# A change to a kernel

A Trainium2 kernel in Tile. Each change is traced through the code before it is run; then its result is given, and at the end why.

## The inputs

From the reference program:

~~~python
D_MODEL = 1024
BATCH = 1
SEQ = 512
DEPTH = 2
CHUNK = 64
QBLOCK = 128
HEAD_DIM = 64
HEADS_A = 8
HEADS_B = 8
WIDTH_A = HEADS_A * HEAD_DIM
WIDTH_B = HEADS_B * HEAD_DIM
D_MIX = WIDTH_A + WIDTH_B
IDX_HEADS = 8
IDX_DIM = 64
TOPK_MAX = 256
N_BUCKETS = 32
MAX_DISTANCE = 128
ALPHA = (2.0 * DEPTH) ** 0.25
DN_BETA = (8.0 * DEPTH) ** -0.25
LN_EPS = 1e-5
SPLIT_SIZES = (WIDTH_A, WIDTH_A, WIDTH_A, WIDTH_A,
               WIDTH_B, WIDTH_B, WIDTH_B, WIDTH_B,
               IDX_HEADS * IDX_DIM, IDX_DIM, IDX_HEADS)
N_IN = int(sum(SPLIT_SIZES))
SPLIT_POINTS = tuple(int(v) for v in np.cumsum(SPLIT_SIZES)[:-1])
V_COLS = ((2 * WIDTH_A, 3 * WIDTH_A), (4 * WIDTH_A + 2 * WIDTH_B, 4 * WIDTH_A + 3 * WIDTH_B))
kernel_name = "hybrid_stickbreak_dsa_deepnorm"
_drawn_inputs = setup_inputs
def setup_inputs(seed: int = 0) -> dict:
    key = jax.random.key(seed)
    k_x, k_in, k_out, k_g, k_b, k_rb = jax.random.split(key, 6)
    x = jax.random.normal(k_x, (BATCH, SEQ, D_MODEL), jnp.float32)
    col_scale = np.ones((N_IN,), np.float32)
    for lo, hi in V_COLS:
        col_scale[lo:hi] = DN_BETA
    w_in = (jax.random.normal(k_in, (DEPTH, D_MODEL, N_IN), jnp.float32)
            * (D_MODEL ** -0.5) * jnp.asarray(col_scale))
    w_out = jax.random.normal(k_out, (DEPTH, D_MIX, D_MODEL), jnp.float32) * (D_MIX ** -0.5) * DN_BETA
    ln_g = 1.0 + 0.02 * jax.random.normal(k_g, (DEPTH, D_MODEL), jnp.float32)
    ln_b = 0.02 * jax.random.normal(k_b, (DEPTH, D_MODEL), jnp.float32)
    rel_bias = 0.5 * jax.random.normal(k_rb, (N_BUCKETS, HEADS_B), jnp.float32)
    return {"x": x, "w_in": w_in, "w_out": w_out, "ln_g": ln_g, "ln_b": ln_b,
            "rel_bias": rel_bias}
def setup_inputs(seed=0):
    import zlib
    import numpy as np
    out = dict(_drawn_inputs(seed))
    spreads = {}
    factors = {'rel_bias': 6.778}
    for name, (base, spread) in spreads.items():
        noise = np.random.default_rng([zlib.crc32(name.encode()), seed]).standard_normal(out[name].shape)
        drawn = base * np.exp(spread * noise) if base else spread * noise
        out[name] = __import__('jax').numpy.asarray(drawn.astype(out[name].dtype))
    for name, factor in factors.items():
        out[name] = (out[name] * factor).astype(out[name].dtype)
    return out
~~~

## The kernel

This version passes the check below.

~~~python
import math
from contextlib import ExitStack
import numpy as np
import concourse.bass as bass
import concourse.tile as tile
from concourse import mybir
from concourse._compat import with_exitstack
from concourse.masks import make_identity
F32 = mybir.dt.float32
F32R = mybir.dt.float32r
BF16 = mybir.dt.bfloat16
AF = mybir.ActivationFunctionType
ALU = mybir.AluOpType
P = 128
D = 1024
S = 512
DEPTH = 2
KC = D // P
NTB = S // P
HD = 64
W256 = 256
TOPK = 128
IDX_HEADS = 8
N_BUCKETS = 32
MAX_DISTANCE = 128
ALPHA = (2.0 * DEPTH) ** 0.25
LN_EPS = 1e-5
SCALE = 1.0 / math.sqrt(HD)
NREL = 640
MASKED = -1.0e30
INADMISSIBLE = -1.0e38
TAKEN = -3.0e38
COL = {
    "A": {"q": 0, "k": 512, "v": 1024, "g": 1536},
    "B": {"q": 2048, "k": 2560, "v": 3072, "g": 3584},
}
GROUPS = [("A", 0), ("A", 1), ("B", 0), ("B", 1)]
def fills(l):
    f = [("I", 1, "q", 11), ("A", 0, "k", 17), ("A", 0, "q", 23)]
    f += [("A", 0, "v", 27), ("A", 1, "g", 30), ("B", 0, "g", 33)] if l == 0 else [("A", 1, "g", 28), ("B", 0, "g", 32)]
    f += [("A", 1, "k", 36), ("A", 1, "q", 39), ("A", 1, "v", 43), ("A", 0, "g", 47), ("B", 1, "g", 49), ("B", 0, "k", 52), ("B", 0, "q", 55)]
    f += [("B", 0, "v", 61), ("B", 1, "k", 66), ("B", 1, "q", 70), ("B", 1, "v", 77)]
    return [(u[:3], u[3]) for u in f]
UNITS = [("I", 0, "q")] + [u for u, _ in fills(0)]
SLOTS = 24 + 64
WEIGHT = (1.0, 1.0, 1.0, 1.0)
FRAC = (0.25, 0.5)
GATE_EXP = 8
P1 = (78, 82, 86, 90)
SPLITS = (76, 78, 81, 85)
SPLIT6 = 84
PREP = (77, 86)
RATE = 1.65
def unit_col(u):
    kind, i, c = u
    return (4096 if kind == "I" else COL[kind][c]) + i * W256
def t5_bucket(rel):
    half = N_BUCKETS // 2
    max_exact = half // 2
    ret = np.where(rel > 0, half, 0)
    n = np.abs(rel)
    edges = [8, 12, 16, 23, 32, 46, 64, 91]
    large = max_exact - 1 + sum((n >= e).astype(np.int64) for e in edges)
    return ret + np.where(n < max_exact, n, large)
@with_exitstack
def tile_hybrid(ctx: ExitStack, tc: tile.TileContext, xt, x, w_in, w_ki, w_out, ln_g, ln_b, rel_bias, onehot, out, depth=DEPTH):
    nc = tc.nc
    V, A, G, T = nc.vector, nc.scalar, nc.gpsimd, nc.tensor
    const = ctx.enter_context(tc.tile_pool(name="const", bufs=1))
    big = ctx.enter_context(tc.tile_pool(name="big", bufs=1))
    wp = ctx.enter_context(tc.tile_pool(name="wp", bufs=4))
    qp = ctx.enter_context(tc.tile_pool(name="qp", bufs=3))
    kp = ctx.enter_context(tc.tile_pool(name="kp", bufs=3))
    vp = ctx.enter_context(tc.tile_pool(name="vp", bufs=2))
    gp = ctx.enter_context(tc.tile_pool(name="gp", bufs=3))
    wk = ctx.enter_context(tc.tile_pool(name="wk", bufs=3))
    tp = ctx.enter_context(tc.tile_pool(name="tp", bufs=2))
    sm = ctx.enter_context(tc.tile_pool(name="sm", bufs=4))
    PS = bass.MemoryType.PSUM
    ppj = ctx.enter_context(tc.tile_pool(name="ppj", bufs=3, space=PS))
    pz = ctx.enter_context(tc.tile_pool(name="pz", bufs=2, space=PS))
    ptr = ctx.enter_context(tc.tile_pool(name="ptr", bufs=2, space=PS))
    po = ctx.enter_context(tc.tile_pool(name="po", bufs=1, space=PS))
    dp = ctx.enter_context(tc.tile_pool(name="dp", bufs=1, space=bass.MemoryType.DRAM))
    ctx.enter_context(tc.manual_schedule(engines={mybir.EngineType.PE, mybir.EngineType.Activation, mybir.EngineType.DVE, mybir.EngineType.Pool}))
    XH = big.tile([P, NTB, KC, P], F32R, name="XH")
    XL = big.tile([P, NTB, KC, P], F32R, name="XL")
    XN = big.tile([P, NTB, D], F32, name="XN")
    M = big.tile([P, 8, S], F32, name="M")
    AT = [[big.tile([P, 13 * P], F32R, name=f"AT{i}{j}") for j in range(2)] for i in range(2)]
    OM = [big.tile([P, S + 1], F32, name=f"OM{i}") for i in range(2)]
    mask = [const.tile([P, P * (b + 1)], BF16, name=f"mask{b}") for b in range(NTB)]
    ident = const.tile([P, P], F32, name="ident")
    identb = const.tile([P, P], BF16, name="identb")
    mhalf = const.tile([P, 1], F32, name="mhalf")
    f_dram = dp.tile([8, NREL], F32, name="f_dram")
    def at_block(t, sb, q0, nq):
        o = sb * 384 + q0 * P
        return t[:, o : o + nq * P]
    def constants():
        make_identity(nc, ident)
        V.tensor_copy(identb, ident)
        V.memset(mask[0], 0.0)
        V.memset(mask[0][0:64, 64:P], MASKED)
        V.memset(mhalf, -0.5)
        for t in OM:
            V.memset(t[:, S : S + 1], 1.0)
        for i in range(2):
            for j in range(2):
                V.memset(at_block(AT[i][j], 3, 2, 1).bitcast(F32), 0.0)
    def split(hi, lo, src, lo_engine=V):
        A.activation(hi, src, AF.Copy)
        lo_engine.tensor_tensor(lo, src, hi, ALU.subtract)
    def twin(dst, src):
        nc.sync.dma_start(dst.bitcast(F32), src.bitcast(F32))
    class Stream:
        def __init__(self, specs):
            self.specs, self.raw, self.done = specs, {}, {}
            self.loaded = self.ready = self.want = 0
        def load(self, upto, pieces=1):
            while self.loaded <= min(upto, self.ready + 1, len(self.specs) - 1):
                i = self.loaded
                src, n = self.specs[i]
                raw = wp.tile([P, 1024], F32, tag="raw", name=f"raw{i}", bufs=2)
                for j in range(pieces):
                    c = slice(j * n // pieces, (j + 1) * n // pieces)
                    nc.sync.dma_start(raw[:, c], src[:, c])
                self.raw[i] = raw
                self.loaded += 1
        def prep(self, upto, lo_engine=G):
            while self.ready <= min(upto, len(self.specs) - 1):
                i = self.ready
                n = self.specs[i][1]
                self.load(i)
                raw = self.raw.pop(i)
                hi = wp.tile([P, 1024], F32R, tag="whi", name=f"whi{i}")
                lo = wp.tile([P, 1024], F32R, tag="wlo", name=f"wlo{i}")
                A.activation(hi[:, :n], raw[:, :n], AF.Copy)
                for c in (slice(0, n // 2), slice(n // 2, n)):
                    lo_engine.tensor_tensor(lo[:, c], raw[:, c], hi[:, c], ALU.subtract)
                self.done[i] = (hi, lo)
                self.ready += 1
                self.load(i + 2)
        def get(self, i, ahead=2):
            self.prep(i)
            self.want = i + ahead
            return self.done[i]
        def prep_ahead(self):
            self.prep(self.want)
    def units(l):
        u = [u for u, _ in fills(l)]
        return ["ki", ("I", 0, "q")] + u if l == 0 else [("A", 0, "v"), "ki", ("I", 0, "q")] + u
    specs, index = [], {}
    for l in range(depth):
        for unit in units(l):
            index[l, unit] = len(specs)
            if unit == "ki":
                specs.append((w_ki[l], 8 * 72))
            else:
                specs += [(w_in[l, UNITS.index(unit), c], 1024) for c in range(2)]
        index[l, "o"] = len(specs)
        specs += [(w_out[l, half, mt], 1024) for half in range(2) for mt in range(4)]
    stream = Stream(specs)
    later = []
    def flush():
        while later:
            later.pop(0)()
    def run(gen):
        for _ in gen:
            flush()
            stream.prep_ahead()
        flush()
    def mm3(o, w, kc, first, last):
        o = o.rearrange("p (a b) -> p a b", b=P)
        T.matmul(o, w[0], XH[:, :, kc, :], start=first, stop=False)
        T.matmul(o, w[0], XL[:, :, kc, :], start=False, stop=False)
        T.matmul(o, w[1], XH[:, :, kc, :], start=False, stop=last)
    def project_t(l, unit, evac):
        n = 72 if unit == "ki" else P
        for c in range(1 if unit == "ki" else 2):
            w = stream.get(index[l, unit] + c)
            acc = ppj.tile([P, S], F32, tag="pj", name="pj")[:n]
            for kc in range(KC):
                mm3(acc, [t[:, kc * n : (kc + 1) * n] for t in w], kc, kc == 0, kc == KC - 1)
                if kc == KC - 1:
                    later.append(lambda c=c, acc=acc: evac(c, acc))
                yield 648
    def project_v(l, unit, vt):
        i = index[l, unit]
        stream.prep(i + 1)
        w = [stream.done[i + h] for h in range(2)]
        vv = vt.rearrange("p t (a r) -> p t a r", r=256)
        for tb in range(NTB):
            if tb:
                stream.want = i + min(tb + 1, 3)
            acc = ppj.tile([P, S], F32, tag="pj", name="pjv")[:, :W256]
            for kc in range(KC):
                whi, wlo = (t[:, (kc % 4) * W256 : (kc % 4 + 1) * W256] for t in w[kc // 4])
                T.matmul(acc, XH[:, tb, kc, :], whi, start=kc == 0, stop=False)
                T.matmul(acc, XL[:, tb, kc, :], whi, start=False, stop=False)
                T.matmul(acc, XH[:, tb, kc, :], wlo, start=False, stop=kc == KC - 1)
                if kc == KC - 1:
                    later.append(lambda tb=tb, acc=acc: evac_v(vv, tb, acc))
                yield 324
    def evac_v(vv, tb, p):
        src = p.rearrange("p (a r d) -> p a r d", r=2, d=HD)
        hi = [vv[:, tb, :, 192 * r : 192 * r + HD] for r in range(2)]
        for r in range(2):
            A.activation(hi[r], src[:, :, r, :], AF.Copy)
        for r in range(2):
            V.tensor_tensor(vv[:, tb, :, HD + HD * r : 2 * HD + HD * r], src[:, :, r, :], hi[r], ALU.subtract)
    def evac_q(tiles, c, p):
        q = qp.tile([P, 2, S], F32R, tag="q", name="q")
        tiles[c] = q
        A.activation(q[0:64, 0, :], p[0:64], AF.Copy)
        A.activation(q[64:128, 1, :], p[64:128], AF.Copy)
        V.tensor_tensor(q[64:128, 0, :], p[0:64], q[0:64, 0, :], ALU.subtract)
        V.tensor_tensor(q[0:64, 1, :], p[64:128], q[64:128, 1, :], ALU.subtract)
    def evac_k(tiles, c, p):
        k = kp.tile([P, 4, S], F32R, tag="k", name="k")
        tiles[c] = k
        A.activation(k[0:64, 0, :], p[0:64], AF.Copy)
        A.activation(k[64:128, 2, :], p[64:128], AF.Copy)
        V.tensor_tensor(k[0:64, 1, :], p[0:64], k[0:64, 0, :], ALU.subtract)
        V.tensor_tensor(k[64:128, 3, :], p[64:128], k[64:128, 2, :], ALU.subtract)
        twin(k[64:128, 0:2, :], k[0:64, 0:2, :])
        twin(k[0:64, 2:4, :], k[64:128, 2:4, :])
    def load_x(kc, n):
        raw = XN.rearrange("p a b -> p (a b)")[:, kc * S : (kc + n) * S]
        nc.sync.dma_start(raw, xt[:, kc * S : (kc + n) * S])
    def split_x(kc):
        src = XN.rearrange("p a b -> p (a b)")[:, kc * S : (kc + 1) * S].rearrange("p (a b) -> p a b", b=P)
        split(XH[:, :, kc, :], XL[:, :, kc, :], src)
    def first_units(evac_ki, evac_qi):
        done = []
        raws = kp.tile([P, 4, S], F32, tag="k", name="raws").rearrange("p a b -> p (a b)")
        raws = [vp.tile([P, NTB, 4 * P], F32, tag="v", name="raw0").rearrange("p a b -> p (a b)"), raws[:, :1024], raws[:, 1024:]]
        for i in range(3):
            done.append(tuple(wp.tile([P, 1024], F32R, tag=tag, name=f"{tag}{i}") for tag in ("whi", "wlo")))
        bias["oh"] = kp.tile([P, 4, S], F32, tag="k", name="oh").rearrange("p a b -> p (a b)")
        accs = [ppj.tile([P, S], F32, tag="pj", name="pj") for _ in range(2)]
        warm = tp.tile([P, S], F32, tag="t", name="warm").bitcast(BF16)
        V.memset(warm[:, :S], 0.0)
        idle = po.tile([P, S], F32, tag="o", name="idle")
        for _ in range(9):
            T.matmul(idle, warm[:, :P], warm[:, :S], start=True, stop=True)
        accs.append(po.tile([P, S], F32, tag="o", name="pjo"))
        cuts = [0, 1, 2, 4, 6, 8]
        for a, b in zip(cuts, cuts[1:]):
            load_x(a, b - a)
            for i in range(3):
                n = specs[i][1] // 8
                nc.sync.dma_start(raws[i][:, a * n : b * n], specs[i][0][:, a * n : b * n])
        stream.loaded = stream.ready = 3
        stream.load(4)
        for a, b in zip(cuts, cuts[1:]):
            for kc in range(a, b):
                split_x(kc)
                if kc == a:
                    for i in range(3):
                        n = specs[i][1] // 8
                        c = slice(a * n, b * n)
                        split(done[i][0][:, c], done[i][1][:, c], raws[i][:, c], lo_engine=G)
                for i in range(3):
                    n = specs[i][1] // 8
                    mm3(accs[i][:n], [t[:, kc * n : (kc + 1) * n] for t in done[i]], kc, kc == 0, kc == KC - 1)
            if a == 0:
                constants()
            if b == 6:
                stream.prep(3, V)
        for i in range(3):
            stream.done[i] = done[i]
        evac_ki(0, accs[0][:72])
        for c in range(2):
            evac_qi(c, accs[c + 1])
        stream.prep(4)
    bias = {}
    def load_bias_table():
        oh = bias["oh"]
        nc.sync.dma_start(oh[:N_BUCKETS, :NREL], onehot)
        nc.sync.dma_start(oh[:N_BUCKETS, NREL : NREL + 8], rel_bias)
    def make_bias_table(second):
        oh = bias["oh"]
        f_sb = oh[:8, 1024 : 1024 + NREL]
        c = slice(512, NREL) if second else slice(0, 512)
        n = c.stop - c.start
        pf = po.tile([P, S], F32, tag="o", name="pf")
        T.matmul(pf[:8, :n], oh[:N_BUCKETS, NREL : NREL + 8], oh[:N_BUCKETS, c], start=True, stop=True)
        A.activation(f_sb[:, c], pf[:8, :n], AF.Copy, scale=1.0 / SCALE)
        if second:
            nc.sync.dma_start(f_dram, f_sb)
    def load_residual():
        for tb in range(NTB):
            nc.sync.dma_start(XN[:, tb], x[tb * P : (tb + 1) * P, :])
    def qk(q, slot, k, ks, qb, n):
        lhs = q[:, slot, qb * P : (qb + 1) * P]
        return (lhs, k[:, ks, :n]), (lhs, k[:, ks + 1, :n])
    class Block:
        def __init__(self, qb):
            self.qb, self.n = qb, P * (qb + 1)
        def product(self, q, slot, k, ks, mask=None, cols=None, spare=False):
            nn = max(self.n, 256)
            self.z = ptr.tile([P, S], F32, tag="tr", name="z") if spare else pz.tile([P, S], F32, tag="z", name="z")
            (a, b), (c, d) = qk(q, slot, k, ks, self.qb, nn)
            T.matmul(self.z[:, :nn], a, b, start=True, stop=False)
            if mask is not None:
                T.matmul(self.z[:, cols], identb, mask, start=False, stop=False, skip_group_check=True)
            T.matmul(self.z[:, :nn], c, d, start=False, stop=True)
        def transpose(self):
            self.tr = ptr.tile([P, S], F32, tag="tr", name="tr")
            for sb in range(self.qb + 1):
                T.transpose(self.tr[:, sb * P : (sb + 1) * P], self.p[:, sb * P : (sb + 1) * P], ident)
        def blocks(self, t):
            b = t[:, self.qb * P : self.qb * P + P]
            return bass.AP(tensor=b.tensor, offset=b.offset, ap=[list(b.ap[0]), [384, self.qb + 1], [1, P]])
        def evacuate(self, at):
            self.src = self.tr[:, : self.n].rearrange("p (s c) -> p s c", c=P)
            A.activation(self.blocks(at[0]), self.src, AF.Copy)
        def evacuate_lo(self, at):
            V.tensor_tensor(self.blocks(at[1]), self.src, self.blocks(at[0]), ALU.subtract)
    turn = {"om": 0, "at": 0}
    def layer(l):
        last_layer = l == depth - 1
        st = {}
        QKV = {}
        absw = sm.tile([P, NTB, 8], F32, tag="absw", name="absw", bufs=1)
        sgn = sm.tile([P, NTB, 8], F32, tag="sgn", name="sgn", bufs=1)
        scores = [None]
        made = set()
        def evac_ki(c, p):
            st["ki"] = ki = kp.tile([P, 4, S], F32R, tag="k", name="ki")
            st["wt"] = tp.tile([P, S], F32, tag="t", name="wt")
            V.tensor_copy(st["wt"][64:72], p[64:72])
            A.activation(ki[0:64, 0, :], p[0:64], AF.Copy)
            V.tensor_tensor(ki[0:64, 1, :], p[0:64], ki[0:64, 0, :], ALU.subtract)
            twin(ki[64:128, 0:2, :], ki[0:64, 0:2, :])
        def head_weights():
            wt = st.pop("wt")
            tw = ptr.tile([P, S], F32, tag="tr", name="tw")
            for tb in range(NTB):
                T.transpose(tw[:, tb * 8 : (tb + 1) * 8], wt[64:72, tb * P : (tb + 1) * P], ident[64:72, 64:72])
            tv = tw[:, : NTB * 8].rearrange("p (a b) -> p a b", b=8)
            V.tensor_scalar(sgn, tv, 0.0, 2.0, ALU.is_ge, ALU.mult)
            V.tensor_scalar(sgn, sgn, -1.0, None, ALU.add)
            V.tensor_tensor(absw, tv, sgn, ALU.mult)
        def gate(pair, p):
            s = tp.tile([P, S], F32, tag="t", name="sig")
            if pair < GATE_EXP:
                A.activation(s, p, AF.Sigmoid)
            else:
                A.activation(s, p, AF.Exp, scale=-1.0)
                V.tensor_scalar(s, s, 1.0, None, ALU.add)
                V.reciprocal(s, s)
            mixed = [("o", pair, h) in made for h in range(2)]
            rows = [slice(0, P)] if mixed[0] == mixed[1] else [slice(0, HD), slice(HD, P)]
            for r, m in zip(rows, mixed):
                if m:
                    V.tensor_tensor(s[r], p[r], s[r], ALU.mult)
                    G.tensor_tensor(M[r, pair, :], M[r, pair, :], s[r], ALU.mult)
                else:
                    V.tensor_tensor(M[r, pair, :], p[r], s[r], ALU.mult)
            made.add(("g", pair))
        def mix(pair, s, o, engine=G):
            hi, lo = (slice(0, 64), slice(64, 128)) if s == 0 else (slice(64, 128), slice(0, 64))
            t = tp.tile([P, S], F32, tag="t", name="mixt")
            A.activation(t[hi], o[lo], AF.Copy)
            if ("g", pair) in made:
                V.tensor_tensor(t[hi], o[hi], t[hi], ALU.add)
                engine.tensor_tensor(M[hi, pair, :], M[hi, pair, :], t[hi], ALU.mult)
            else:
                V.tensor_tensor(M[hi, pair, :], o[hi], t[hi], ALU.add)
            made.add(("o", pair, s))
        def mix_split(pairs, tbs, lo_engine=G):
            src = M[:, pairs, tbs.start * P : tbs.stop * P].rearrange("p m (a b) -> p m a b", b=P)
            hi, lo = (t[:, tbs, pairs, :].rearrange("p a m b -> p m a b") for t in (XH, XL))
            split(hi, lo, src, lo_engine=lo_engine)
        def project(unit):
            kind, i, c = unit
            g = (kind, i)
            if c == "v":
                QKV[unit] = vp.tile([P, NTB, 4 * P], F32R, tag="v", name="vt")
                return project_v(l, unit, QKV[unit])
            if c == "g":
                return project_t(l, unit, lambda j, p: gate(2 * GROUPS.index(g) + j, p))
            QKV[unit] = [None, None]
            evac = evac_q if c == "q" else evac_k
            return project_t(l, unit, lambda j, p: evac(QKV[unit], j, p))
        class Index(Block):
            def __init__(self, h, qb):
                super().__init__(qb)
                self.h = h
            def stage0(self):
                q = QKV["I", self.h // 4, "q"][self.h % 4 // 2]
                self.product(q, self.h % 2, st["ki"], 0, spare=(3 * self.h + self.qb) % 2 == 0)
            def stage1(self):
                self.r = wk.tile([P, S], F32, tag="w", name="relu")
                A.activation(self.r[:, : self.n], self.z[:, : self.n], AF.Relu, scale=absw[:, self.qb, self.h : self.h + 1])
            def stage2(self):
                qb, h, n = self.qb, self.h, self.n
                if h == 0:
                    if qb == 1:
                        for b in range(1, NTB):
                            scores.append(gp.tile([P, S], F32, tag="g", name=f"scores{b}")[:, : P * (b + 1)])
                    V.tensor_scalar(scores[qb], self.r[:, :n], sgn[:, qb, h : h + 1], None, ALU.mult)
                else:
                    V.scalar_tensor_tensor(scores[qb], self.r[:, :n], sgn[:, qb, h : h + 1], scores[qb], op0=ALU.mult, op1=ALU.add)
                if h == IDX_HEADS - 1:
                    V.memset(scores[qb][0:64, n - 64 : n], INADMISSIBLE)
        class Head:
            def __init__(self, kind, i, hh):
                self.kind, self.i, self.hh = kind, i, hh
                self.pair, self.s = 2 * GROUPS.index((kind, i)) + hh // 2, hh % 2
                self.at = AT[turn["at"] % 2]
                turn["at"] += 1
            def operands(self):
                q, k = (QKV[self.kind, self.i, c][self.hh // 2] for c in "qk")
                return q, self.s, k, 2 * self.s
            def load(self):
                h = 4 * self.i + self.hh
                self.g = gp.tile([P, S], F32, tag="g", name="gbias")
                base = f_dram[h : h + 1, 0:S]
                nc.sync.dma_start(self.g, bass.AP(tensor=base.tensor, offset=base.offset, ap=[[1, P], [1, S]]))
                self.mn, self.sums, self.rec = (sm.tile([P, NTB], F32, tag=t, name=t) for t in ("mn", "sums", "rec"))
            def values(self):
                vt = QKV[self.kind, self.i, "v"]
                self.o = po.tile([P, S], F32, tag="o", name="o")
                for n, (sb, q0, j) in enumerate((sb, q0, j) for sb, q0 in ((0, 0), (1, 1), (2, 2), (3, 2)) for j in range(2)):
                    T.matmul(self.o[:, q0 * P :], vt[:, sb, self.hh * P : (self.hh + 1) * P], at_block(self.at[j], sb, q0, NTB - q0), start=n == 0, stop=n == 7)
        class Stick(Block):
            def __init__(self, head, qb):
                super().__init__(qb)
                self.head = head
            def stage0(self):
                self.product(*self.head.operands())
            def stage1(self):
                n = self.n
                self.om = OM[turn["om"] % 2]
                turn["om"] += 1
                self.p = wk.tile([P, S], F32, tag="w", name="be")
                A.activation(self.om[:, S - n : S], self.z[:, :n], AF.Sigmoid, scale=-SCALE)
                A.activation(self.p[:, :n], self.z[:, :n], AF.Sigmoid, scale=SCALE)
                for t, fill in ((self.om[:, S - P : S], 1.0), (self.p[:, n - P : n], 0.0)):
                    G.affine_select(out=t, in_=t, compare_op=ALU.is_gt, fill=fill, base=0, pattern=[[-1, P]], channel_multiplier=1)
            def stage2(self):
                n = self.n
                rev = self.om[:, S - n : S][:, ::-1]
                V.tensor_tensor_scan(rev, rev, rev, 1.0, ALU.mult, ALU.min)
                V.tensor_tensor(self.p[:, :n], self.p[:, :n], self.om[:, S + 1 - n : S + 1], ALU.mult)
        class Soft(Block):
            def __init__(self, head, qb):
                super().__init__(qb)
                self.head = head
            def stage0(self):
                if self.qb == 0:
                    self.head.load()
                self.product(*self.head.operands(), mask=mask[self.qb], cols=slice(0, self.n))
            def stage1(self):
                h, n, b = self.head, self.n, slice(self.qb, self.qb + 1)
                self.p = wk.tile([P, S], F32, tag="w", name="p")
                p = self.p[:, :n]
                V.tensor_tensor_reduce(out=p, in0=self.z[:, :n], in1=h.g[:, :n][:, ::-1], scale=-SCALE, scalar=3.0e38, op0=ALU.add, op1=ALU.min, accum_out=h.mn[:, b])
            def stage1b(self):
                h, b = self.head, slice(self.qb, self.qb + 1)
                p = self.p[:, : self.n]
                A.activation(p, p, AF.Exp, bias=h.mn[:, b], scale=-1.0, accum_out=h.sums[:, b])
            def stage2(self):
                h, b = self.head, slice(self.qb, self.qb + 1)
                p = self.p[:, : self.n]
                V.reciprocal(h.rec[:, b], h.sums[:, b])
                V.tensor_scalar(p, p, h.rec[:, b], None, ALU.mult)
        tasks = [Index(h, qb) for h in range(IDX_HEADS) for qb in range(1, NTB)]
        for kind, i in GROUPS:
            for hh in range(4):
                head = Head(kind, i, hh)
                tasks += [(Stick if kind == "A" else Soft)(head, qb) for qb in range(NTB)]
        def p1(tb, mts=range(3)):
            def add(acc):
                r = residual(tb, 0)
                V.scalar_tensor_tensor(r, r, ALPHA, acc, op0=ALU.mult, op1=ALU.add)
            return out_project(0, mts, tb, add)
        def residual(tb, half):
            return XN[:, tb, half * S : (half + 1) * S]
        def out_project(half, mts, tb, evac):
            acc = ppj.tile([P, S], F32, tag="pj", name="pjo")
            n = 0
            for mt in mts:
                w = stream.done[index[l, "o"] + 4 * half + mt]
                for j in range(2):
                    m = 2 * mt + j
                    whi, wlo = (t[:, j * S : (j + 1) * S] for t in w)
                    T.matmul(acc, XH[:, tb, m, :], whi, start=n == 0, stop=False)
                    T.matmul(acc, XL[:, tb, m, :], whi, start=False, stop=False)
                    n += 1
                    T.matmul(acc, XH[:, tb, m, :], wlo, start=False, stop=n == 2 * len(mts))
                    if n == 2 * len(mts):
                        later.append(lambda: evac(acc))
                    yield 648
        queue, total = [], 0
        pins = [(0, 7 * 648)]
        for unit, by in fills(l):
            total += 16 * 648
            queue.append(lambda unit=unit: project(unit))
            pins.append((by, total))
        pins.append((P1[0], total))
        for tb, by in enumerate(P1[1:]):
            total += 6 * 648
            queue.append(lambda tb=tb: p1(tb))
            pins.append((by, total))
        def warp(s):
            if s < 24:
                return s
            a = int(s) // 4 * 4
            f = s - a
            return a + sum(w * min(1.0, max(0.0, f - i)) for i, w in enumerate(WEIGHT))
        def target(s):
            s = warp(s)
            for (a, ca), (b, cb) in zip(pins, pins[1:]):
                if s <= b:
                    return ca + (cb - ca) * max(0.0, (s - a) / max(b - a, 1e-9))
            return total
        st["done"] = 0
        st["gen"] = None
        def fill(s):
            while st["done"] < target(s) - 300:
                if st["gen"] is None:
                    if not queue:
                        return
                    st["gen"] = queue.pop(0)()
                step = next(st["gen"], None)
                if step is None:
                    st["gen"] = None
                else:
                    st["done"] += step
        rounds = [qb for _ in range(TOPK // 8) for qb in range(1, NTB)]
        def topk_rounds(s):
            n = 48 - len(rounds)
            for _ in range(min(int(RATE * (warp(s + 1) - 25)) - n, len(rounds))):
                qb = rounds.pop(0)
                m8 = sm.tile([P, 8], F32, tag=f"m8{qb}", name="m8", bufs=2)
                V.max(m8, scores[qb])
                V.match_replace(scores[qb], m8, scores[qb], TAKEN)
                if not rounds:
                    for b in range(1, NTB):
                        V.tensor_scalar(mask[b], scores[b], -2.0e38, MASKED, ALU.is_gt, ALU.mult)
        if l:
            QKV["A", 0, "v"] = nxt["v"]
        qi = [None, None]
        QKV["I", 0, "q"] = qi
        if l == 0:
            first_units(evac_ki, lambda c, p: evac_q(qi, c, p))
        else:
            run(project_t(l, "ki", evac_ki))
            run(project(("I", 0, "q")))
        fill(0)
        head_weights()
        def at(t):
            return tasks[t] if 0 <= t < len(tasks) else None
        for s in range(SLOTS + 3):
            done, old = at(s - 3), at(s - 2)
            done = done if isinstance(done, (Stick, Soft)) and done.qb == NTB - 1 else None
            old = old if isinstance(old, (Stick, Soft)) else None
            if at(s):
                tasks[s].stage0()
            if at(s - 1):
                tasks[s - 1].stage2()
            if at(s):
                tasks[s].stage1()
            flush()
            fill(s + FRAC[0])
            if old:
                old.transpose()
                old.evacuate(old.head.at)
            if isinstance(at(s), Soft):
                tasks[s].stage1b()
            if old:
                old.evacuate_lo(old.head.at)
            if s in SPLITS:
                tb = SPLITS.index(s)
                mix_split(slice(0, 6), slice(tb, tb + 1))
            if s == SPLIT6:
                mix_split(slice(6, 7), slice(0, NTB))
            if 25 <= s:
                topk_rounds(s)
            fill(s + FRAC[1])
            if done:
                done.head.values()
                last = s == SLOTS + 2
                mix(done.head.pair, done.head.s, done.head.o, V if last else G)
            fill(s + 1)
            stream.prep_ahead()
            if l == 0 and s == 1:
                load_residual()
                load_bias_table()
            if l == 0 and s in (6, 9):
                make_bias_table(s == 9)
            if s == 72:
                gb = kp.tile([P, 2, D], F32, tag="k", name="gb")
                for j, t in enumerate((ln_g, ln_b)):
                    row = t[l : l + 1, :]
                    nc.sync.dma_start(gb[:, j, :], bass.AP(tensor=row.tensor, offset=row.offset, ap=[[0, P], [1, D]]))
            if s == PREP[0]:
                stream.prep(index[l, "o"] + 2)
            if s == PREP[1]:
                stream.prep(index[l, "o"] + 3)
        run(st["gen"] or ())
        assert not queue
        o0 = index[l, "o"]
        for tb in range(len(P1) - 1, NTB):
            run(p1(tb))
        mix_split(slice(7, 8), slice(0, NTB), V)
        stream.prep(o0 + 4)
        stats = sm.tile([P, NTB, 2, 6], F32, tag="stats", name="stats", bufs=1)
        for tb in range(NTB):
            def add(acc):
                r = residual(tb, 0)
                V.tensor_tensor(r, acc, r, ALU.add)
                V.bn_stats(stats[:, tb, 0, :], r)
            run(out_project(0, (3,), tb, add))
            if tb == 1:
                stream.prep(o0 + 6)
        stream.prep(o0 + 7)
        def normalise(tb, acc):
            r = residual(tb, 1)
            V.scalar_tensor_tensor(r, r, ALPHA, acc, op0=ALU.mult, op1=ALU.add)
            V.bn_stats(stats[:, tb, 1, :], r)
            mv = sm.tile([P, 2], F32, tag="mv", name="mv")
            V.bn_aggr(mv, stats[:, tb].rearrange("p a b -> p (a b)"))
            rs = sm.tile([P, 2], F32, tag="rs", name="rs")
            V.tensor_scalar(rs[:, 0:1], mv[:, 1:2], LN_EPS, None, ALU.add)
            G.tensor_tensor(rs[:, 1:2], rs[:, 0:1], mhalf, ALU.pow)
            for half in range(2):
                r = residual(tb, half)
                V.scalar_tensor_tensor(r, r, mv[:, 0:1], gb[:, 0, half * S : (half + 1) * S], op0=ALU.subtract, op1=ALU.mult)
            for half in range(2):
                r = residual(tb, half)
                V.scalar_tensor_tensor(r, r, rs[:, 1:2], gb[:, 1, half * S : (half + 1) * S], op0=ALU.mult, op1=ALU.add)
                if last_layer:
                    nc.sync.dma_start(out[tb * P : (tb + 1) * P, half * S : (half + 1) * S], r)
        def turn_over(tb):
            for c in range(2):
                tr = ptr.tile([P, S], F32, tag="tr", name="trx")
                for k in range(4):
                    T.transpose(tr[:, k * P : (k + 1) * P], XN[:, tb, (4 * c + k) * P : (4 * c + k + 1) * P], ident)
                hi = XH[:, tb, 4 * c : 4 * c + 4, :].rearrange("p a b -> p (a b)")
                lo = XL[:, tb, 4 * c : 4 * c + 4, :].rearrange("p a b -> p (a b)")
                A.activation(hi, tr, AF.Copy)
                V.tensor_tensor(lo, tr, hi, ALU.subtract)
        for tb in range(NTB):
            gen = out_project(1, range(4), tb, lambda acc: normalise(tb, acc))
            if tb == 3 and not last_layer:
                next(gen), next(gen), next(gen)
                stream.prep(o0 + 8)
                next(gen), next(gen)
                stream.prep(o0 + 9)
            run(gen)
            if tb and tb < 3 and not last_layer:
                turn_over(tb - 1)
        if not last_layer:
            unit = ("A", 0, "v")
            nxt["v"] = vp.tile([P, NTB, 4 * P], F32R, tag="v", name="vt")
            gen = project_v(l + 1, unit, nxt["v"])
            for tb in range(NTB):
                for _ in range(KC):
                    next(gen)
                flush()
                stream.prep_ahead()
                if tb < 2:
                    turn_over(tb + 2)
            run(gen)
        return
    nxt = {}
    for l in range(depth):
        layer(l)
def pack(inputs):
    x = np.asarray(inputs["x"])[0]
    w_in, w_out = np.asarray(inputs["w_in"]), np.asarray(inputs["w_out"])
    n = w_in.shape[0]
    w = w_in.reshape(n, 8, P, -1)
    units = []
    for u in UNITS:
        cols = w[..., unit_col(u) : unit_col(u) + W256]
        if u[2] == "v":
            cols = cols.reshape(n, 2, 4, P, W256).transpose(0, 1, 3, 2, 4)
        else:
            cols = cols.reshape(n, 8, P, 2, P).transpose(0, 3, 2, 1, 4)
        units.append(cols.reshape(n, 2, P, 1024))
    units = np.stack(units, axis=1)
    wo = w_out.reshape(n, 4, 2, P, 2, S).transpose(0, 4, 1, 3, 2, 5)
    rel = P - 1 - np.arange(NREL)
    onehot = (t5_bucket(rel)[None, :] == np.arange(N_BUCKETS)[:, None]).astype(np.float32)
    return {
        "xt": np.ascontiguousarray(x.reshape(S, KC, P).transpose(2, 1, 0)).reshape(P, KC * S),
        "x": np.ascontiguousarray(x),
        "w_in": units,
        "w_ki": np.ascontiguousarray(w[..., 4608:4680].transpose(0, 2, 1, 3)).reshape(n, P, 8 * 72),
        "w_out": np.ascontiguousarray(wo).reshape(n, 2, 4, P, 1024),
        "ln_g": np.ascontiguousarray(inputs["ln_g"]),
        "ln_b": np.ascontiguousarray(inputs["ln_b"]),
        "rel_bias": np.ascontiguousarray(inputs["rel_bias"]),
        "onehot": onehot,
    }
def kernel(**inputs):
    import concourse.bacc as _bacc
    import concourse.tile as _tile
    from concourse.bass_utils import run_bass_kernel_spmd as _run
    nc = _bacc.Bacc("TRN2", target_bir_lowering=False, num_devices=1)
    packed = pack(inputs)
    arrays, args = {}, []
    for name, a in packed.items():
        arrays[f"in_{name}_dram"] = a
        args.append(nc.dram_tensor(f"in_{name}_dram", a.shape, mybir.dt.from_np(a.dtype), kind="ExternalInput").ap())
    args.append(nc.dram_tensor("out_0_dram", (S, D), F32, kind="ExternalOutput").ap())
    with _tile.TileContext(nc) as tc:
        tile_hybrid(tc, *args)
    r = _run(nc, [arrays], core_ids=[0])
    return r.results[0]["out_0_dram"].reshape(1, S, D)
~~~

## The check

Each version is built for the chip and then run in the instruction-level simulator with its race detector on. The run must end, and the outputs must be finite and agree with the reference within bounds. A version can fail by a data race, a semaphore race, a deadlock, NaN or inf, wrong values, a read of memory that it has not written, or a refusal by the build. The simulator fills memory that was never written with NaN and refuses most reads of bytes that still belong to an earlier tile. Tile gives a tile its slot at its first write; tiles of one tag take their slots in the order in which the code first writes them, while other ready work may be reordered; a deadlock over slots is found when the kernel is built.

## Change 1, to the kernel above

~~~diff
--- before.py
+++ after.py
@@ -35,22 +35,27 @@
     "B": {"q": 2048, "k": 2560, "v": 3072, "g": 3584},
 }
 GROUPS = [("A", 0), ("A", 1), ("B", 0), ("B", 1)]
-def fills(l):
-    f = [("I", 1, "q", 11), ("A", 0, "k", 17), ("A", 0, "q", 23)]
-    f += [("A", 0, "v", 27), ("A", 1, "g", 30), ("B", 0, "g", 33)] if l == 0 else [("A", 1, "g", 28), ("B", 0, "g", 32)]
-    f += [("A", 1, "k", 36), ("A", 1, "q", 39), ("A", 1, "v", 43), ("A", 0, "g", 47), ("B", 1, "g", 49), ("B", 0, "k", 52), ("B", 0, "q", 55)]
-    f += [("B", 0, "v", 61), ("B", 1, "k", 66), ("B", 1, "q", 70), ("B", 1, "v", 77)]
-    return [(u[:3], u[3]) for u in f]
-UNITS = [("I", 0, "q")] + [u for u, _ in fills(0)]
-SLOTS = 24 + 64
-WEIGHT = (1.0, 1.0, 1.0, 1.0)
+IDX_SLOTS = 24
+SLOTS = IDX_SLOTS + 64
+PAUSE = 8
+RATE = 1.4
 FRAC = (0.25, 0.5)
-GATE_EXP = 8
-P1 = (78, 82, 86, 90)
+PREFILL = 7
+P1 = (79, 83, 87, 91)
 SPLITS = (76, 78, 81, 85)
 SPLIT6 = 84
 PREP = (77, 86)
-RATE = 1.65
+HEAD_PINS = (11, 24, 25)
+A_PINS = ((28.2, 31.4, 34.6, 37.8, 40.5, 44.2, 47.4, 50.6, 53.4, 56), (29, 32.5, 36, 39.5, 43, 46.5, 50, 53.4, 56))
+B_PINS = (62, 67, 71, 78)
+def fills(l):
+    units = [("I", 1, "q"), ("A", 0, "k"), ("A", 0, "q")]
+    units += [("A", 0, "v")] * (l == 0)
+    units += [("A", 1, "g"), ("B", 0, "g"), ("A", 1, "k"), ("A", 1, "q"), ("A", 1, "v")]
+    units += [("A", 0, "g"), ("B", 1, "g"), ("B", 0, "k"), ("B", 0, "q")]
+    units += [("B", 0, "v"), ("B", 1, "k"), ("B", 1, "q"), ("B", 1, "v")]
+    return list(zip(units, HEAD_PINS + A_PINS[min(l, 1)] + B_PINS, strict=True))
+UNITS = [("I", 0, "q")] + [u for u, _ in fills(0)]
 def unit_col(u):
     kind, i, c = u
     return (4096 if kind == "I" else COL[kind][c]) + i * W256
@@ -345,20 +350,13 @@
             V.tensor_tensor(absw, tv, sgn, ALU.mult)
         def gate(pair, p):
             s = tp.tile([P, S], F32, tag="t", name="sig")
-            if pair < GATE_EXP:
-                A.activation(s, p, AF.Sigmoid)
+            A.activation(s, p, AF.Sigmoid)
+            if ("o", pair, 1) in made:
+                V.tensor_tensor(s, p, s, ALU.mult)
+                G.tensor_tensor(M[:, pair, :], M[:, pair, :], s, ALU.mult)
             else:
-                A.activation(s, p, AF.Exp, scale=-1.0)
-                V.tensor_scalar(s, s, 1.0, None, ALU.add)
-                V.reciprocal(s, s)
-            mixed = [("o", pair, h) in made for h in range(2)]
-            rows = [slice(0, P)] if mixed[0] == mixed[1] else [slice(0, HD), slice(HD, P)]
-            for r, m in zip(rows, mixed):
-                if m:
-                    V.tensor_tensor(s[r], p[r], s[r], ALU.mult)
-                    G.tensor_tensor(M[r, pair, :], M[r, pair, :], s[r], ALU.mult)
-                else:
-                    V.tensor_tensor(M[r, pair, :], p[r], s[r], ALU.mult)
+                assert ("o", pair, 0) not in made
+                V.tensor_tensor(M[:, pair, :], p, s, ALU.mult)
             made.add(("g", pair))
         def mix(pair, s, o, engine=G):
             hi, lo = (slice(0, 64), slice(64, 128)) if s == 0 else (slice(64, 128), slice(0, 64))
@@ -496,7 +494,7 @@
                         later.append(lambda: evac(acc))
                     yield 648
         queue, total = [], 0
-        pins = [(0, 7 * 648)]
+        pins = [(0, PREFILL * 648)]
         for unit, by in fills(l):
             total += 16 * 648
             queue.append(lambda unit=unit: project(unit))
@@ -506,14 +504,7 @@
             total += 6 * 648
             queue.append(lambda tb=tb: p1(tb))
             pins.append((by, total))
-        def warp(s):
-            if s < 24:
-                return s
-            a = int(s) // 4 * 4
-            f = s - a
-            return a + sum(w * min(1.0, max(0.0, f - i)) for i, w in enumerate(WEIGHT))
         def target(s):
-            s = warp(s)
             for (a, ca), (b, cb) in zip(pins, pins[1:]):
                 if s <= b:
                     return ca + (cb - ca) * max(0.0, (s - a) / max(b - a, 1e-9))
@@ -532,9 +523,8 @@
                 else:
                     st["done"] += step
         rounds = [qb for _ in range(TOPK // 8) for qb in range(1, NTB)]
-        def topk_rounds(s):
-            n = 48 - len(rounds)
-            for _ in range(min(int(RATE * (warp(s + 1) - 25)) - n, len(rounds))):
+        def topk_rounds(upto):
+            while rounds and 48 - len(rounds) < upto:
                 qb = rounds.pop(0)
                 m8 = sm.tile([P, 8], F32, tag=f"m8{qb}", name="m8", bufs=2)
                 V.max(m8, scores[qb])
@@ -556,17 +546,25 @@
         def at(t):
             return tasks[t] if 0 <= t < len(tasks) else None
         for s in range(SLOTS + 3):
+            if s == IDX_SLOTS:
+                tasks[s - 1].stage2()
+                for step in range(PAUSE):
+                    fill(s + (step + 1) / PAUSE)
+                    flush()
+                    topk_rounds(step + 1)
+                    stream.prep_ahead()
+            now = s + (s >= IDX_SLOTS)
             done, old = at(s - 3), at(s - 2)
             done = done if isinstance(done, (Stick, Soft)) and done.qb == NTB - 1 else None
             old = old if isinstance(old, (Stick, Soft)) else None
             if at(s):
                 tasks[s].stage0()
-            if at(s - 1):
+            if at(s - 1) and s != IDX_SLOTS:
                 tasks[s - 1].stage2()
             if at(s):
                 tasks[s].stage1()
             flush()
-            fill(s + FRAC[0])
+            fill(now + FRAC[0])
             if old:
                 old.transpose()
                 old.evacuate(old.head.at)
@@ -579,14 +577,14 @@
                 mix_split(slice(0, 6), slice(tb, tb + 1))
             if s == SPLIT6:
                 mix_split(slice(6, 7), slice(0, NTB))
-            if 25 <= s:
-                topk_rounds(s)
-            fill(s + FRAC[1])
+            if s >= IDX_SLOTS:
+                topk_rounds(PAUSE + RATE * (s + 1 - IDX_SLOTS))
+            fill(now + FRAC[1])
             if done:
                 done.head.values()
                 last = s == SLOTS + 2
                 mix(done.head.pair, done.head.s, done.head.o, V if last else G)
-            fill(s + 1)
+            fill(now + 1)
             stream.prep_ahead()
             if l == 0 and s == 1:
                 load_residual()
~~~

### Trace

1. Hunks in order.
- Constants: `GATE_EXP`, `WEIGHT` go; `IDX_SLOTS=24`, `PAUSE=8`, `PREFILL=7`, pin tuples come; `RATE` 1.4; `P1` becomes (79,83,87,91). `fills` is rebuilt.
- `gate`: sigmoid only, whole-tile write of `M[:, pair, :]`, an assert; tags "t", "pj".
- `pins` start: 7*648, same number.
- `warp` removed from `target`.
- `topk_rounds(upto)`: count-driven; `scores`, tags `m8{qb}`, `mask`.
- Main loop: a pause at s=24, `now = s + (s >= 24)`, guarded `stage2`, fills on `now`.

2. Names and lengths. Layer 0 units: 3+1+5+4+4 = 17; pins 3+10+4 = 17. Layer 1: 16 against 3+9+4 = 16. `strict=True` holds. The unit order equals the old one, so `UNITS`, `pack` and `index` are unchanged, and the stream stays in consumption order. `warp` and `GATE_EXP` have no remaining users.

3. First Stick operands. Is A0's q written before `tasks[24].stage0()`? The pins are A0k 24 and A0q 25. The last pause step does `fill(s + (step + 1) / PAUSE)` = fill(25), giving target 48*648. The loop stops only at done >= target-300, and done moves in 648s, so all 48 steps are issued. Both `evac_q` closures are appended before the final yields, and `flush()` follows inside the same pause step. Closed: `tiles[c] = q` is set before stage0.

4. Later operands need a flush before the read (for q and k, before the reading slot), since `fill` never flushes.
- A1q[0], read at s=40: the flush at s=39 sees work up to fill(40). Unit A1q spans 37.8 to 40.5, so fraction 0.815 covers the half at 39.15. In layer 1 the pin is 39.5, also enough.
- B0q, pin 56, read at s=56: fill(56) ends s=54, flush at 55.
- B1k 67 and B1q 71: before s=72.
- B0v 62, read by `values()` at s=62: fill(63) ends s=61, flush in 62.
- B1v 78, read at s=78: fill(78) ends s=76, flush in 77.
- A0v 28.2 is read at 30, A1v 44.2 at 46. All closed.

5. Top-k. Does the pause touch incomplete scores? `tasks[s - 1].stage2()` for task 23 (h=7, qb=3) precedes the rounds and writes the final sum and the INADMISSIBLE memset. The guard `s != IDX_SLOTS` stops a second accumulation. The pause takes upto 1..8, one round each. At s=24 upto is 9.4, so rounds go to 10. At s=51 it is 8+1.4*28 = 47.2, and 47 < 47.2 admits round 48, whose tail writes the masks. `mask` is first read at s=56. The three "g" tiles holding scores are released at s=51, before `head.load()` asks for a "g" slot. No deadlock and no missing mask.

6. Slots of tag "k" (3).
- A0k[1] (pin 24) needs `oh` free; its last use is s=9. `ki` is last read in task 23's stage0.
- A1k[0] (about 36.2) takes ki's slot; A1k[1] (37.8) needs A0k[0], last read s=31.
- B0k[0] (52) needs A0k[1], last read s=39; B0k[1] (53.4) needs A1k[0], s=47.
- B1k[0] (64.5) needs A1k[1], s=55. B1k[1] (67, s=65 or 66) needs B0k[0], last read s=63.
- `gb` at s=72 needs B0k[1], s=71.
Each release is already issued in program order.

7. Slots of tag "q" (3) in the pause. A0q[0] is evacuated near 24.5 and A0q[1] at 25. I0q and I1q[0] are past their last reads (tasks 11, 17), and I1q[1]'s last read was task 23. A1q[0] takes I1q[1]'s slot; A1q[1] at 40.5 needs A0q[0], s=31. B0q needs A0q[1] (39) and A1q[0] (47). B1q needs A1q[1] (55) and B0q[0] (63). Closed. Tag "v" (2): B0v from 56 needs A0v, last `values` at s=42; B1v from about 72.75 needs A1v, s=58.

8. Could unflushed accumulators exceed ppj's three banks? The steepest non-pause rate is 10368/2.6 = 3988 per slot against 5184 per transposed accumulator. For v units it is 3240 per slot against 2592, so at most two are appended with one open. The pause runs 1296 per step with a flush each. Entering it, fill(24) leaves one A0k accumulator pending and fill(24.125) opens one more. There is no jump after the pause: fill(25) is followed by fill(25.25). Three suffice.

9. Weight slots (whi/wlo, 4). `get` sets want = i+2; `project_v` rises to i+3 at tb=2, i.e. four live. `stream.prep(index[l, "o"] + 2)` at s=77 needs a B1v weight released. B1v's last matmul is issued by fill(78) at the end of s=76 (324 remaining exceeds 300). `prep(o+3)` at s=86 fills the fourth slot, and want stays at o+1. Closed.

10. `gate` assertion. Mixes of pair 1 fall at s=38 and 42, of pair 0 at 30 and 34. A0g spans 44.2 to 47.4 (layer 1: 43 to 46.5), so its halves are evacuated at s>=43, both heads mixed: the product branch is right. A1g (pairs 2,3) ends 31.4 or 29, first mix s=46. B0g ends before s=62, B1g by 50.6 before s=78. No half-mixed pair exists, so the assert never fires and the full-row product equals the old result. Operands stay legal: PSUM and SBUF for Vector, SBUF only for Pool, which the Trainium skill's PSUM page requires since GpSimd has no PSUM port.

11. XH/XL overwrite by `mix_split`. Split of tb 0 at s=76: B1v's tb 0 matmuls end at pin time 72.75, while now is already 77. Split of tb 1 at s=78 follows the whole of B1v. Readers: p1(0) begins in s=78 at fill(79.5) (486-300 > 0), after split s=76 and prep s=77. p1(1) begins past 83, p1(2) past 87, after splits 78 and 81. They read m 0..5; SPLIT6 writes m=6 at s=84, after the pair 6 mix at s=82. Closed.

12. End of loop. s=90 gives fill(92), beyond the last pin 91, so target is total and the queue empties; `assert not queue` holds. `st["gen"]` may be exhausted or pending, and `run` handles both.

13. Weighing. Engine order is manual and the edits only move whole operations; each moved read still follows its writer and each slot request follows its release. The riskiest new access is task 24's read of A0 q and k, closed by fill(25) and the `flush()` in the pause. The second is the half-mixed gate, closed by the 43..47.4 window lying after s=42. No fault was found; the forecast is a pass.

Verdict before the run: it passes the check (chance of passing: 93 in 100).

### Result

The version passed the check.

## Why change 1 passed

A near version deadlocked:

~~~text
DeadlockException: Deadlock detected!
Tile gbias_2363 (needed by I-2364, InstDMACopy from kernel.py::422) is waiting for a slot of tag 'g' of pool 'gp' (bufs=3); all of that tag's slots are held by scores1_379, scores2_380, scores3_381.
Tile raw33_2413 (needed by I-2414, InstDMACopy from kernel.py::127) is waiting for a slot of tag 'raw' of pool 'wp' (bufs=2); all of that tag's slots are held by raw31_2216, raw32_2264.
If the tiles on a line above must be live at the same time, raise bufs= for their tag or give some of them another tag.
  line 713, in kernel: with _tile.TileContext(nc) as tc:
~~~

From that version to this one (the hunks that bear on the fault; 3 others are left out):

~~~diff
--- before.py
+++ after.py
@@ -36,20 +36,25 @@
 }
 GROUPS = [("A", 0), ("A", 1), ("B", 0), ("B", 1)]
-def fills(l):
-    f = [("I", 1, "q", 11), ("A", 0, "k", 17), ("A", 0, "q", 23)]
-    f += [("A", 0, "v", 27), ("A", 1, "g", 30), ("B", 0, "g", 33)] if l == 0 else [("A", 1, "g", 28), ("B", 0, "g", 32)]
-    f += [("A", 1, "k", 36), ("A", 1, "q", 39), ("A", 1, "v", 43), ("A", 0, "g", 47), ("B", 1, "g", 49), ("B", 0, "k", 52), ("B", 0, "q", 55)] if l == 0 else [("A", 1, "k", 36), ("A", 1, "q", 39), ("A", 1, "v", 43), ("A", 0, "g", 47), ("B", 1, "g", 49), ("B", 0, "k", 52), ("B", 0, "q", 55)]
-    f += [("B", 0, "v", 61), ("B", 1, "k", 66), ("B", 1, "q", 70), ("B", 1, "v", 77)]
-    return [(u[:3], u[3]) for u in f]
-UNITS = [("I", 0, "q")] + [u for u, _ in fills(0)]
-SLOTS = 24 + 64
-WEIGHT = (1.0, 1.0, 1.0, 1.0)
+IDX_SLOTS = 24
+SLOTS = IDX_SLOTS + 64
+PAUSE = 8
+RATE = 1.4
 FRAC = (0.25, 0.5)
-GATE_EXP = 8
-P1 = (78, 82, 86, 90)
+PREFILL = 7
+P1 = (79, 83, 87, 91)
 SPLITS = (76, 78, 81, 85)
 SPLIT6 = 84
 PREP = (77, 86)
-RATE = 1.5
+HEAD_PINS = (11, 24, 25)
+A_PINS = ((28.2, 31.4, 34.6, 37.8, 40.5, 44.2, 47.4, 50.6, 53.4, 56), (29, 32.5, 36, 39.5, 43, 46.5, 50, 53.4, 56))
+B_PINS = (62, 67, 71, 78)
+def fills(l):
+    units = [("I", 1, "q"), ("A", 0, "k"), ("A", 0, "q")]
+    units += [("A", 0, "v")] * (l == 0)
+    units += [("A", 1, "g"), ("B", 0, "g"), ("A", 1, "k"), ("A", 1, "q"), ("A", 1, "v")]
+    units += [("A", 0, "g"), ("B", 1, "g"), ("B", 0, "k"), ("B", 0, "q")]
+    units += [("B", 0, "v"), ("B", 1, "k"), ("B", 1, "q"), ("B", 1, "v")]
+    return list(zip(units, HEAD_PINS + A_PINS[min(l, 1)] + B_PINS, strict=True))
+UNITS = [("I", 0, "q")] + [u for u, _ in fills(0)]
 def unit_col(u):
     kind, i, c = u
@@ -507,12 +505,5 @@
             queue.append(lambda tb=tb: p1(tb))
             pins.append((by, total))
-        def warp(s):
-            if s < 24:
-                return s
-            a = int(s) // 4 * 4
-            f = s - a
-            return a + sum(w * min(1.0, max(0.0, f - i)) for i, w in enumerate(WEIGHT))
         def target(s):
-            s = warp(s)
             for (a, ca), (b, cb) in zip(pins, pins[1:]):
                 if s <= b:
@@ -533,7 +524,6 @@
                     st["done"] += step
         rounds = [qb for _ in range(TOPK // 8) for qb in range(1, NTB)]
-        def topk_rounds(s):
-            n = 48 - len(rounds)
-            for _ in range(min(int(RATE * (warp(s + 1) - 25)) - n, len(rounds))):
+        def topk_rounds(upto):
+            while rounds and 48 - len(rounds) < upto:
                 qb = rounds.pop(0)
                 m8 = sm.tile([P, 8], F32, tag=f"m8{qb}", name="m8", bufs=2)
@@ -557,4 +547,12 @@
             return tasks[t] if 0 <= t < len(tasks) else None
         for s in range(SLOTS + 3):
+            if s == IDX_SLOTS:
+                tasks[s - 1].stage2()
+                for step in range(PAUSE):
+                    fill(s + (step + 1) / PAUSE)
+                    flush()
+                    topk_rounds(step + 1)
+                    stream.prep_ahead()
+            now = s + (s >= IDX_SLOTS)
             done, old = at(s - 3), at(s - 2)
             done = done if isinstance(done, (Stick, Soft)) and done.qb == NTB - 1 else None
@@ -580,12 +578,12 @@
             if s == SPLIT6:
                 mix_split(slice(6, 7), slice(0, NTB))
-            if 25 <= s:
-                topk_rounds(s)
-            fill(s + FRAC[1])
+            if s >= IDX_SLOTS:
+                topk_rounds(PAUSE + RATE * (s + 1 - IDX_SLOTS))
+            fill(now + FRAC[1])
             if done:
                 done.head.values()
                 last = s == SLOTS + 2
                 mix(done.head.pair, done.head.s, done.head.o, V if last else G)
-            fill(s + 1)
+            fill(now + 1)
             stream.prep_ahead()
             if l == 0 and s == 1:
~~~

The place most likely to break is tag `g` (`bufs=3`). All three slots hold `scores` until the last top-k round and its `mask` writes. `head.load()` asks for one in `stage0` of s=56, ahead of that slot's `topk_rounds`.

In the near version `int(RATE * (warp(s + 1) - 25))` with RATE 1.5 and all-ones `WEIGHT` gives 46 rounds at s=55 and 48 only at s=56. The `gbias` DMA therefore waits for slots held by `scores1`, `scores2` and `scores3`. The Vector op of s=56 that reads `gbias` is traced before the two remaining rounds and the mask writes, and `manual_schedule` plausibly keeps that order, so a cycle forms. The message names the holders, not the Vector pair, so that link is likely. The `raw` line is likely a consequence of the same stall.

Here the pause does 8 rounds, then `topk_rounds(PAUSE + RATE * (s + 1 - IDX_SLOTS))` reaches 47.2 at s=51, and the `while` runs round 48. That is five slots before s=56. The kernel before the change was protected by 1.65, which gives 49.5 (capped at 48) at s=54. The deciding rule comes from the message and the code: a slot frees only after the last access of its tile, which for `scores` is the last reader. The build refused the near version, so nothing of it reached a chip.

The trace in hindsight. Step 5 decided it: 47.2 at s=51 admits round 48, and the `g` slots are free before `head.load()`. The near version's message shows this was the live risk, although step 13 ranked task 24's operands and the half-mixed gate above it. Recounts agree elsewhere: 17 and 16 units, 48 steps by fill(25), pair 0 mixes at s=30 and 34, p1(0) starting at fill(79.5). The pass settles the slot questions of steps 6, 7 and 9, the bank count of step 8 and the assert of step 10.

To carry over. When a change re-paces work that holds all slots of a tag, compute the slot in which its last access is issued and compare it with the first request of the next tenant, counting order within that same slot.
